# A change to a kernel

A Trainium2 kernel in raw Bass. Each change is traced through the code before it is run; then its result is given, and at the end why.

## The inputs

From the reference program:

~~~python
D_MODEL = 1024
BATCH = 1
SEQ = 1024
DEPTH = 2
DEC_BATCH = 8
DEC_SEQ = 1
PAST_LEN = 1024
PAGE_SIZE = 128
N_A = DEPTH // 2
N_B = DEPTH - N_A
M_HEADS = 4
M_DK = 128
M_DV = 256
M_CHUNK = 64
M_IN = 2 * M_HEADS * M_DK + 2 * M_HEADS * M_DV + 2 * M_HEADS
D_FF = 2816
CONV_W = 3
MLA_HEADS = 16
Q_LORA = 384
KV_LORA = 256
QK_NOPE = 64
QK_ROPE = 32
V_HEAD = 64
ROPE_THETA = 10000.0
Q_BLOCK = 128
ATT_SCALE = (QK_NOPE + QK_ROPE) ** -0.5
EPS = 1e-6
kernel_name = 'yoco_mlstm_mla_convffn_adaln_step'
~~~

## The kernel

This version passes the check below. Parts that the changes do not touch are left out, as marked.

~~~python
from contextlib import ExitStack, contextmanager
import concourse.bass as bass
from concourse import mybir
F32 = mybir.dt.float32
F32R = mybir.dt.float32r
I32 = mybir.dt.int32
ALU = mybir.AluOpType
ACT = mybir.ActivationFunctionType
AX = mybir.AxisListType
P = 128
D = 1024
KT = D // P
SEQ = 1024
NS = 8
NT = SEQ + NS
# ... lines 16 to 18 left out
DV = 256
NCK = SEQ // P
NF = 2816 // P
EPS = 1e-6
MH = 16
KVL = 256
ATT_SCALE = float(64 + 32) ** -0.5
# ... lines 26 to 28 left out
NMOD = 112
G_HEAD, GPH = 4, 3
# ... lines 31 to 36 left out
U_DQ = U_DKV + 3
U_PAIR = U_DQ + 3
# ... lines 39 to 49 left out
T_DKV = T_N2 + 1
T_DQ = T_DKV + 3
# ... lines 52 to 62 stand in the diff
    SPLIT_UNITS += [("heads", 2 * _i + 2)] if _i < PAIRS // 2 - 1 else []
    SPLIT_UNITS += [("out", _i, 1)]
SPLIT_UNITS = [("heads", 0)] + SPLIT_UNITS
# ... lines 66 to 96 left out
ATT_STEPS = [s for p in range(PAIRS) for s in pair_steps(p)]
ATT_STEPS += [("sums", MH - 1), ("convert", PAIRS - 1)] + [("out", PAIRS // 2 - 1, k) for k in range(KT)]
RING = [s for s in ATT_STEPS if s[0] not in ("samples", "product", "convert")]
AT = {s: k for k, s in enumerate(RING)}
class Steps:
    def __init__(self, eng, sem):
        self.eng, self.sem, self.base, self.k, self.i, self.per = eng, sem, 0, 0, None, 0
    def done(self, ins):
        ins.then_inc(self.sem, 1)
        self.k += 1
    def sync(self):
        at = self.base + self.k
        self.eng.wait_ge(self.sem, at if self.i is None else self.i * self.per + at)
    def link(self, ins):
        self.done(ins)
        self.sync()
    @contextmanager
    def loop(self, start, end, per):
        self.base += self.k - start * per
        self.k, self.per = 0, per
        with self.eng.Fori(start, end) as i:
            self.i = i
            yield i
            assert self.k == per, (self.k, per)
        self.base += end * per
        self.k, self.i = 0, None
# ... lines 123 to 125 left out
def program(nc, t, ctx):
    def sem(name):
        return ctx.enter_context(nc.semaphore(name))
    ps = ctx.enter_context(nc.psum_tensor("ps", [P, 8, 512], F32))
# ... lines 130 to 133 left out
    def flat(T, n, off=0):
        o = 1536 * (T % 2) + off
        return psf[:, o:o + n]
    START, LIMIT = 16512, 229344
    class Region:
        def __init__(self, at):
            self.at = at
        def __call__(self, name, shape, dt=F32):
            n = 4
            for d in shape[1:]:
                n *= d
            n = (n + 31) // 32 * 32
            out = nc.alloc_sbuf_tensor_at(name, shape, dt, offset=self.at)
            self.at += n
            assert self.at <= LIMIT, (name, self.at, LIMIT)
            return out
    R = Region(START)
# ... lines 151 to 154 left out
    araw = [R(f"ada_raw{j}", [P, KT, P]) for j in range(2)]
# ... lines 156 to 158 left out
    sel = R("ada_select", [P, NC9])
# ... lines 160 to 162 left out
    ident = R("ident", [P, P])
    ones = R("ones", [P, P])
    nsm = R("norm_samples", [P, KT, NS])
# ... lines 166 to 169 left out
    R = Region(BASE)
    hnh_m, hnl_m = R("hn_head_m", [P, KT, NT], F32R), R("hn_rest_m", [P, KT, NT], F32R)
    o_nbuf = R.at
    nbuf_m = R("norm_buf_m", [P, 4160])
    o_pair = R.at
    dm, p_ = R("decay", [P, NCK, P]), R("p_m", [P, SEQ])
    wk, qw = R("wk", [P, NCK, P]), R("qw", [P, SEQ])
    R.at = o_pair
    oh, ol = R("o_head", [P, 2, NT], F32R), R("o_rest", [P, 2, NT], F32R)
# ... lines 179 to 200 left out
    Q = Region(o_pair)
    g_, li, lf, m_ = (Q(n, [HEADS, NT]) for n in ("gate_g", "gate_li", "gate_lf", "gate_m"))
    Q = Region(o_hs)
    t3 = Q("gate_cols", [96, SEQ])
    rows = Q("gate_rows", [HEADS, 3, NT])
    Q = Region(o_bc + 4128)
    b_ = Q("gate_b", [HEADS, NT])
    Q = Region(o_bc + 8256)
    reset = Q("gate_reset", [HEADS, SEQ])
    nb = lambda t_, k, n=SEQ: t_[:, k * n:(k + 1) * n]
    M = dict(hnh=hnh_m, hnl=hnl_m, qT=nbuf_m[:, 0:NT], kT=nbuf_m[:, NT:2 * NT],
# ... lines 212 to 214 left out
             dm=dm, p=p_, wk=wk, qw=qw, oh=oh, ol=ol, hs=hs, va=va, bc=bc, cs=cs, caug=caug, ns=ns_,
             bs=bs, cols=cols, colh=colh, cmask=cmask, kiw=kiw, prod=prod, vs=vs, sd=sd, sh=sh,
             sq2=sq2, sv=sv, hv=hv, hd=hd, gh=gh, ghl=ghl, bg=bg, m0=m0, mp=mp, g=g_, li=li, lf=lf,
# ... lines 218 to 224 stand in the diff
    hi.append(R("w_hi2", [P, KT, P], F32R))
    lo.append(R("w_lo2", [P, KT, P], F32R))
    R = Region(o_va)
# ... lines 228 to 230 left out
    TOP = LIMIT - 2 * 4 * KT * P
    ada_rows.append(Region(TOP - 4096)("ada_rows_f", [P, 2, 512]))
    araw0 = Region(BASE)("ada_raw_start", [P, 4 * G_HEAD, KT, P])
    def ffn_buffers(n):
        R = Region(BASE)
        d = {}
        d["hnh"], d["hnl"] = R(f"hn_head_f{n}", [P, KT, NT], F32R), R(f"hn_rest_f{n}", [P, KT, NT], F32R)
        nbuf = R(f"norm_buf_f{n}", [P, 4096])
# ... lines 239 to 242 left out
        d["htmp"] = R(f"h_tmp{n}", [P, 2, NT])
        d["cw"], d["cwl"] = R(f"conv_w{n}", [P, NF, 4]), R(f"conv_w_now{n}", [P, 2, 4])
# ... lines 245 to 258 stand in the diff
    L["cos"], L["sin"] = R("cos", [P, NT]), R("sin", [P, NT])
# ... lines 260 to 266 stand in the diff
    nbuf_l = R("norm_buf_l", [P, 4 * NT])
    L["ckr"] = R("ck_raw", [P, 2, NT])
    L["sqt"] = nbuf_l[:, 3 * NT:4 * NT]
    acc_l = R("norm_acc_l", [P, NT])
    rstd_l = R("rstd_l", [P, NT])
    assert R.at <= TOP, (R.at, TOP)
    L["cqr"] = nbuf_l[:, 0:3 * NT].rearrange("p (j n) -> p j n", j=3)
# ... lines 274 to 284 stand in the diff
    N = dict(qsn=qsn, qsp=qsp)
    o_mask = R.at
# ... lines 287 to 290 left out
    o_att = R.at
# ... lines 292 to 295 left out
    N["pr"] = [R(f"p_later{e}", [P, SEQ - P]) for e in range(2)]
    N["ath"], N["atl"] = R("att_head", [P, 2, SEQ], F32R), R("att_rest", [P, 2, SEQ], F32R)
    assert R.at <= TOP, R.at
# ... lines 299 to 328 stand in the diff
    ones_ready = sem("ones_ready")
# ... lines 330 to 338 left out
    w_split = sem("w_split")
    w_head = sem("w_head")
    a_used = sem("a_used")
# ... lines 342 to 346 left out
    full = sem("full")
    sq_ready = sem("sq_ready")
    sq_used = sem("sq_used")
# ... lines 350 to 355 left out
    x_done = sem("x_done")
# ... lines 357 to 388 left out
    ring_full = sem("ring_full")
# ... lines 390 to 405 left out
    at_head = sem("at_head")
# ... lines 407 to 428 stand in the diff
    def ev(eng, T, i=0, tper=0):
        eng.wait_ge(free[T % 2], T // 2 + 1 + i * (tper // 2))
    def take(T, i=0, tper=0):
        if not (isinstance(i, int) and T // 2 + i * (tper // 2) == 0):
            nc.tensor.wait_ge(free[T % 2], T // 2 + i * (tper // 2))
    def load_unit(u, i=0, per=0, n=KT):
        if not (isinstance(i, int) and u + i * per < 2):
            nc.sync.wait_ge(w_split, u - 1 + i * per)
        at = u + i * per
        nc.sync.dma_start(raw[u % 2][:, 0:n, :], t["w_units"][bass.ds(at, 1), :, 0:n, :]
                          .rearrange("a p k c -> p (a k) c")).then_inc(w_loaded[u % 2], 16)
    def split_unit(u, i, per, free_fill, tper, n=KT):
# ... lines 441 to 444 left out
        pool.tensor_tensor(hi[s][:, 0:n, :], raw[u % 2][:, 0:n, :],
                           ones[:, :].unsqueeze(1).to_broadcast([P, n, P]), ALU.mult).then_inc(w_head, 1)
# ... lines 447 to 453 left out
    def load_ada(u, i=0, per=0):
        if not (isinstance(i, int) and u + i * per < 4 * G_HEAD + 2):
            nc.sync.wait_ge(a_used, u - 1 + i * per)
        at = u + i * per
        nc.sync.dma_start(araw[u % 2][:, :, :], t["ada_units"][bass.ds(at, 1)]
                          .rearrange("a p k c -> p (a k) c")).then_inc(a_loaded[u % 2], 16)
# ... lines 460 to 466 left out
    def pe_ada_unit(a, bank, w):
        for k in range(2):
            kt = 2 * a + k
# ... lines 470 to 494 left out
        at = 4 * g + i * (4 * per)
# ... lines 496 to 500 left out
        for p_, (w, v) in enumerate(((wh, xh), (wh, xl), (wl, xh))):
# ... lines 502 to 506 left out
    def pe_up(u, i, per, T, tper, xh, xl, wait_k=None, part_used=None):
# ... lines 508 to 510 left out
        for kt in range(KT):
# ... lines 512 to 518 left out
    def pe_up_two(u, T, xh, xl, wait_k, samples=0):
# ... lines 520 to 523 left out
        for kt in range(KT):
# ... lines 525 to 530 left out
    def pe_down(us, i, per, T, tper, tiles, tile_ready=None):
# ... lines 532 to 540 left out
    def dve_add_down(T, i, tper, gate, tmp):
        dve = nc.vector
        for m in range(KT):
# ... lines 544 to 550 left out
            dve.scalar_tensor_tensor(x[:, m, 2 * CH:SEQ], v[:, 2, 0:SEQ - 2 * CH], g,
                                     x[:, m, 2 * CH:SEQ], ALU.mult, ALU.add).then_inc(x_done, 1)
            dve.tensor_tensor(tmp[:, m, :], v[:, 2, SEQ - 2 * CH:CH], mod[:, gate + m, 1:NC9],
                              ALU.mult).then_inc(free[(T + m) % 2], 1)
        ev(dve, T + KT - 1, i, tper)
        dve.tensor_tensor(x[:, :, SEQ:NT], x[:, :, SEQ:NT], tmp[:, :, :], ALU.add)\
           .then_inc(x_done, 1)
    def act_squares(n, x_final, B):
        act = nc.scalar
        for k in range(KT):
            x_final(k)
# ... lines 562 to 570 stand in the diff
        return lambda k: nc.scalar.wait_ge(x_done, xd + k + 1)
    def pool_sum_squares(n, B):
        pool, acc, sq = nc.gpsimd, B["acc"], B["sq"]
        for k in range(1, KT - 1):
# ... lines 575 to 581 stand in the diff
        nc.vector.tensor_reduce(B["acc"][:, SEQ:NT], nsm[:, :, :].rearrange("p k s -> p s k"),
# ... lines 583 to 588 stand in the diff
        for a, b in SUMS[:2]:
# ... lines 590 to 596 stand in the diff
    def act_rstd(T, width, dst):
        act = nc.scalar
        A.link(act.activation(ln_now[:, :], ones[:, 0:1], ACT.Ln))
        fl(act, T)
        A.link(act.activation(dst, flat(T, NT), ACT.Ln, scale=1.0 / width, bias=eps[:, 0:1]))
        act.activation(dst, dst, ACT.Exp, scale=-0.5).then_inc(free[T % 2], 1)
    def dve_norm_out(n, T, gain, scale_tile, shift_tile, B, S, used=None, keep=False, between=None):
        dve = nc.vector
        hnh, hnl, xr, hf, rstd = B["hnh"], B["hnl"], B["xr"], B["hf"], B["rstd"]
# ... lines 606 to 633 left out
    def act_norm_out(n, shift_tile, B, used=None):
# ... lines 635 to 806 left out
        sp = nc.sync
# ... lines 808 to 936 left out
        qT, kT, vT, va, p_, wk, qw, ca, hs = (M[n] for n in ("qT", "kT", "vT", "va", "p", "wk", "qw", "caug", "hs"))
# ... lines 938 to 1187 left out
                dve.tensor_tensor(M["ol"][:, j, :], M["of"][:, j, :], M["oh"][:, j, :].bitcast(F32),
                                  ALU.subtract).then_inc(hho_ready, 1)
# ... lines 1190 to 1202 left out
    HALF = [slice(0, 64), slice(64, P)]
# ... lines 1204 to 1206 left out
    def ring_take(step):
        F = AT[step]
# ... lines 1209 to 1212 left out
    def emptied(eng, step):
        eng.wait_ge(ring_free[AT[step] % 3], AT[step] // 3 + 1)
# ... lines 1215 to 1251 left out
        for k, (tile, r) in enumerate(((N["ql"][0], AUG[0]), (N["kl"][0], AUG[0]), (N["qh"][1], slice(32, 64)),
                                       (N["kh"][1], slice(32, 64)))):
# ... lines 1254 to 1274 left out
                pool.tensor_tensor(N["ql"][e][ROT[e], :], N["rot"][ROT[e], 0:SEQ], N["qh"][e][ROT[e], :].bitcast(F32),
                                   ALU.subtract).then_inc(rot_rest, 1)
# ... lines 1277 to 1334 left out
        for r, T, sums in ((3, T_CKN, L["ck_sum"]), (4, T_QN, L["cq_sum"])):
# ... lines 1336 to 1376 left out
        T = T_DKV + 2
# ... lines 1378 to 1387 left out
        S.done(dve.tensor_copy(L["kps"][:, :], L["kpr"][64:96, SEQ:NT]))
# ... lines 1389 to 1393 left out
        S.link(dve.tensor_copy(L["cks"][:, :, :], L["ckr"][:, :, SEQ:NT]))
# ... lines 1395 to 1400 left out
        qh, ql, kh, kl = N["qh"], N["ql"], N["kh"], N["kl"]
# ... lines 1402 to 1470 left out
        def scores(h, j):
            step, e, p = ("scores", h, j), h % 2, h // 2
            if j == 0:
                emptied(pe, ("turn", h))
                emptied(pe, ("queries", p))
                emptied(pe, ("keys", p))
                pe.wait_ge(rot_rest, h + 1)
                if p == 0:
                    pe.wait_ge(rows_set, 3 + 5 * e)
                    pe.wait_ge(k_rot_rest, 2)
            ring_take(step)
            q0, r, tk = j * P, ROWS[e], slice(j * P, (j + 1) * P)
            w = SEQ - q0
            for p_, (a, b) in enumerate(((kh, qh), (kh, ql), (kl, qh))):
                for c in range(0, w, 512):
                    n = min(512, w - c)
                    pe.matmul(ring_slot(step, n, c), a[e][r, tk], b[e][r, q0 + c:q0 + c + n],
                              start=(p_ == 0), stop=(p_ == 2 and c > 0))
            pe.matmul(ring_slot(step, P), N["am_r"][:, :], N["id_r"][:, :], start=False, stop=True)\
              .then_inc(ring_full, 1)
        def product(h, j):
            e, p = h % 2, h // 2
            if j == 0:
                if h >= 2:
                    pe.wait_ge(o_free, h - 1)
                if e == 0:
                    pe.wait_ge(smp_act, 2 * p + 2)
                    pe.wait_ge(smp_dve, p + 1)
            if h % 4 == 0 and j % 2 == 0:
                emptied(pe, ("values", p // 2, j // 2))
            emptied(pe, ("scores", h, j))
            tiles = probabilities(N, h, j).rearrange("p (n q) -> p n q", q=P)
            c = P * (p % 2) + 64 * e
            for half in range(2):
                t0 = j + (j + half) % 2
                if t0 < NCK:
                    mm = pe.matmul(ps[HALF[half], 6 + e, (t0 // 2) * P:512], N["v"][:, j, c:c + 64],
                                   tiles[:, t0 - j::2, :], start=(j == 0), stop=(j == NCK - 2 + half))
            mm.then_inc(pv_done, 1)
# ... lines 1510 to 1559 left out
        def exps(h):
            for j in range(NCK):
                filled(act, ("scores", h, j))
                if j == 0:
                    if h >= 2:
                        filled(act, ("sums", h - 2))
                elif later(h, j) >= 2:
                    n = later(h, j) - 2
                    act.wait_ge(pv_done, 8 * (n // 7) + n % 7 + 2)
                    act.wait_ge(p_added, n + 1)
                act.activation(probabilities(N, h, j), ring_slot(("scores", h, j), SEQ - j * P), ACT.Exp)\
                   .then_inc(ring_free[AT["scores", h, j] % 3], 1)
# ... lines 1572 to 1597 left out
    def dve_attention(S, L, N):
        dve = nc.vector
        qh, ql, kh, kl = N["qh"], N["ql"], N["kh"], N["kl"]
# ... lines 1601 to 1653 left out
                ins = dve.tensor_tensor(kl[e][HALF[e], :], ring_slot(("keys", p))[HALF[e]],
                                        kh[e][HALF[e], :].bitcast(F32), ALU.subtract)
# ... lines 1656 to 1667 left out
                S.link(dve.tensor_tensor(N["qsp"][:, 2 * p + e, :], N["tas"][r, :], N["tbs"][r, :], ALU.add))
            dve.sem_inc(smp_dve, 1)
        def evict(step):
            F = AT.get(step)
            if step[0] == "max":
                _, h, qt = step
                filled(dve, step)
                dve.tensor_reduce(N["nm"][:, h % 2, qt:qt + 1], ring_slot(step, (qt + 1) * P), AX.X, ALU.max,
                                  negate=True).then_inc(ring_free[F % 3], 1)
# ... lines 1677 to 1710 left out
        evict(("sums", MH - 1))
        evict(("convert", PAIRS - 1))
        for m in range(KT):
# ... lines 1714 to 1797 stand in the diff
            mm = pe.transpose(ps[0:NS, 7, j * P:(j + 1) * P], L["cks"][:, j, :], ident[:, :])
# ... lines 1799 to 1892 stand in the diff
    @block.sync
    def _(sp):
        for dst, name in ((sc[:, 0:KT * NC9].rearrange("p (k c) -> p k c", c=NC9), "c"), (b_ada, "b_ada"), (gn, "gains"), (ident, "ident"), (cmask, "cmask"),
                          (reset, "reset"), (gf, "g_final"), (gh, "g_head"), (bg, "b_gates"), (m0, "state_m")):
            sp.dma_start(dst[tuple(slice(None) for _ in dst.shape)], t[name]).then_inc(s_const, 16)
        for k in range(KT):
            sp.dma_start(x[:, k, :], t["x"][:, k, :]).then_inc(x_loaded, 16)
        for u in range(4 * G_HEAD):
            sp.dma_start(araw0[:, u, :, :], t["ada_units"][u]).then_inc(a0_loaded[u // 4], 16)
        load_unit(U_GATES)
        sp_mlstm(M)
        for l, (n, F, U) in enumerate(((1, F0, U_FF0), (4, F1, U_FF1))):
# ... lines 1905 to 1912 stand in the diff
                    load_unit(U_DKV + k)
# ... lines 1914 to 1927 left out
    def _(pool):
# ... lines 1929 to 1931 left out
        pool_sum_squares(1, B1)
        pool_ffn(U_FF0, T_FF0, T_N1 - 1)
# ... lines 1934 to 1940 stand in the diff
    def _(act):
# ... lines 1942 to 1963 left out
        act.dma_start(t["kpe_out"], L["kpr"][64:96, :]).then_inc(out_done, 16)
# ... lines 1965 to 1972 stand in the diff
        act_squares(4, x_added(226), F1)
        act_rstd(T_N4, D, F1["rstd"][:, :])
    @block.tensor
    def _(pe):
# ... lines 1977 to 1987 left out
        pe_ffn(1, U_FF0, T_FF0, F0, G_FF)
        pe_total(2, 2, T_N2, B2)
# ... lines 1990 to 1996 stand in the diff
    def _(dve):
        S = Steps(dve, dve_step)
        dve.memset(eps[:, :], EPS).then_inc(ones_ready, 1)
        dve.memset(ones[:, :], 1.0).then_inc(ones_ready, 1)
# ... lines 2001 to 2010 left out
        dve.wait_ge(a_free, G_HEAD)
# ... lines 2012 to 2037 left out
def kernel(**a):
# ... lines 2039 to 2074 left out
    wuk, wuv = a["w_uk"].reshape(2, 128, 16, 64), a["w_uv"].reshape(2, 128, 16, 64)
# ... lines 2076 to 2134 left out
    t["row_scratch"] = nc.dram_tensor("row_scratch", (4, 3, 1032), _mybir.dt.float32, kind="Internal").ap()
# ... lines 2136 to 2141 left out
    kp = r["kpe_out"].T
# ... lines 2143 to 2149 left out
~~~

## The check

Each version is built for the chip and then run in the instruction-level simulator with its race detector on. The run must end, and the outputs must be finite and agree with the reference within bounds. A version can fail by a data race, a semaphore race, a deadlock, NaN or inf, wrong values, a read of memory that it has not written, or a refusal by the build. The simulator fills memory that was never written with NaN and refuses most reads of bytes that still belong to an earlier tile.

## Change 1, to the kernel above

~~~diff
--- before.py
+++ after.py
@@ -52,11 +52,15 @@
 T_CKN = T_DQ + 3
 T_QN = T_CKN + 1
 T_SAMP = T_QN + 1
-TPS = 4
-T_N3 = T_SAMP + NS * TPS
+GS = 4
+TURNS = [[("keys", b, s, a) for s in range(GS) for a in range(2)] + [("rotated", b)] for b in range(2)]
+SAMPLE_FILLS = [("q_latent",), ("q_turned",)] + TURNS[0] + [("scores", 0)] + TURNS[1][0:5] + [("probs", 0)] \
+    + TURNS[1][5:] + [("scores", 1), ("probs", 1)]
+TS = {name: T_SAMP + k for k, name in enumerate(SAMPLE_FILLS)}
+T_N3 = T_SAMP + len(SAMPLE_FILLS)
 T_FF1 = T_N3 + 1
 T_N4 = T_FF1 + FF_FILLS
-PER = {"dve_m": 34, "dve_z": 28}
+PER = {"dve_m": 34}
 PAIRS, SPLIT_UNITS = MH // 2, []
 for _i in range(PAIRS // 2):
     SPLIT_UNITS += [("values", _i, 0), ("values", _i, 1), ("heads", 2 * _i + 1), ("out", _i, 0)]
@@ -218,7 +222,7 @@
              m=m_, b=b_, t3=t3, rows=rows, reset=reset, tmp=tmp,
              act_per=22, dve_per=PER["dve_m"])
     B0 = dict(hnh=hnh_m, hnl=hnl_m, acc=acc_m, rstd=rstd_m,
-              sq=nbuf_m[:, 0:2048].rearrange("p (j n) -> p j n", j=2),
+              sq=[nbuf_m[:, 0:1024], nbuf_m[:, 1024:2048]],
               xr=nbuf_m[:, 0:2048].rearrange("p (j n) -> p j n", j=2),
               hf=nbuf_m[:, 2048:4096].rearrange("p (j n) -> p j n", j=2))
     R = Region(LIMIT - 2 * 4 * KT * P)
@@ -245,14 +249,15 @@
         d["cb"], d["cbl"] = R(f"conv_buf{n}", [P, NF, 2, NS]), R(f"conv_buf_now{n}", [P, 2, 2, NS])
         d["co"], d["keep"] = R(f"conv_out{n}", [P, NF, 10]), R(f"conv_keep{n}", [P, 2, 10])
         d["cv"], d["sil"] = nbuf[:, 0:NT], nbuf[:, NT:2 * NT]
-        d["sq"] = d["xr"] = nbuf[:, 0:2048].rearrange("p (j n) -> p j n", j=2)
+        d["sq"] = [nbuf[:, 0:1024], nbuf[:, 1024:2048]]
+        d["xr"] = nbuf[:, 0:2048].rearrange("p (j n) -> p j n", j=2)
         d["hf"] = nbuf[:, 2048:4096].rearrange("p (j n) -> p j n", j=2)
         d["tmp"] = tmp
         assert R.at <= TOP - 4096
         return d
     F0, F1 = ffn_buffers(0), ffn_buffers(1)
     R = Region(BASE)
-    B1 = dict(F0, sq=R("norm_squares_f0", [P, 2, SEQ]), acc=R("norm_sum_f0", [P, NT]))
+    B1 = dict(F0, sq=[R(f"norm_squares_f0{k}", [P, SEQ]) for k in range(2)], acc=R("norm_sum_f0", [P, NT]))
     R = Region(BASE)
     L = {}
     L["ckh"], L["ckl"] = R("ck_head", [P, 2, NT], F32R), R("ck_rest", [P, 2, NT], F32R)
@@ -260,7 +265,8 @@
     o_kpr = R.at
     L["kpr"] = R("k_rot", [P, NT])
     L["cks"], L["kps"] = R("ck_samples", [P, 2, NS]), R("k_rot_samples", [32, NS])
-    qsn, qsp = R("q_samples", [64, MH, NS]), R("q_rot_samples", [32, MH, NS])
+    L["pt"] = R("pages", [1, NS * NCK], I32)
+    qsn, qsp = R("q_samples", [64, MH + 3, NS]), R("q_rot_samples", [32, MH, NS])
     o_L = R.at
     hn_L = [R("hn_head_l", [P, KT, NT], F32R)]
     hn_L.append(R("hn_rest_l", [P, KT, NT], F32R))
@@ -274,11 +280,11 @@
     L["ck_sum"], L["cq_sum"] = acc_l[:, :], rstd_l[:, :]
     L["ta0"], L["tb0"] = acc_l, L["kpr"]
     BL = dict(hnh=hn_L[0], hnl=hn_L[1], acc=acc_l, rstd=rstd_l,
-              sq=nbuf_l[:, 0:2048].rearrange("p (j n) -> p j n", j=2),
+              sq=[nbuf_l[:, 0:1024], nbuf_l[:, 1024:2048]],
               xr=nbuf_l[:, 0:2048].rearrange("p (j n) -> p j n", j=2),
               hf=nbuf_l[:, 2048:4096].rearrange("p (j n) -> p j n", j=2))
     R = Region(o_L)
-    sq_l = R("norm_squares_l", [P, 2, SEQ])
+    sq_l = [R(f"norm_squares_l{k}", [P, SEQ]) for k in range(2)]
     B2 = dict(BL, sq=sq_l, acc=R("norm_sum_l", [P, NT]))
     R = Region(o_L)
     L["cqh"], L["cql"] = R("cq_head", [P, 3, NT], F32R), R("cq_rest", [P, 3, NT], F32R)
@@ -299,30 +305,42 @@
     N["att"] = araw[1][:, :, :].rearrange("p k c -> p (k c)")
     N["ta"], N["tb"] = L["sin"][0:64, 0:SEQ], araw[0][0:64, :, :].rearrange("p k c -> p (k c)")
     N["rot"] = L["kpr"]
-    R = Region(o_att)
     Z = {}
-    Z["wuk"], Z["wuv"] = R("w_uk_turned", [64, MH, KVL]), R("w_uv_plain", [P, 2, SEQ])
+    Q = Region(o_L)
+    o_wuk = Q.at
+    Z["wuk"], Z["wuv"] = Q("w_uk_turned", [64, MH, KVL]), Q("w_uv_plain", [P, 2, SEQ])
+    sq_f1 = [None, Q("norm_squares_f11", [P, SEQ])]
+    R = Region(Q.at)
     E = Region(BASE)
     sum_f1 = E("norm_sum_f1", [P, NT])
-    early = [(E(f"pages_ckv{j}", [P, NCK, KVL]), E(f"pages_kpe{j}", [P, NCK, 32])) for j in range(2)]
-    Z["pt"] = E("pages", [1, NS * NCK], I32)
+    halves = lambda at, name: [Region(o)(f"{name}{k}", [P, NCK // 2, KVL]) for k, o in enumerate(at)]
+    pages = [[halves((E.at + 8192 * s, E.at + 8192 * s + 4096), f"pages_early{s}_") for s in range(2)]]
+    E.at += 16384
+    o_kp = E.at
+    Z["kp"] = [E("pages_kpe0", [P, NCK, GS, 32]), Region(74112 + 4096)("pages_kpe1", [P, NCK, GS, 32])]
     assert E.at <= o_kpr
-    Z["kc"] = [early[j][0] for j in range(2)] + [R(f"pages_ckv{j}", [P, NCK, KVL]) for j in (2, 3)]
-    Z["kp"] = [early[j][1] for j in range(2)] + [R(f"pages_kpe{j}", [P, NCK, 32]) for j in (2, 3)]
-    Z["ckt"] = R("ck_rows", [NS, KVL])
-    Q = Region(o_L)
-    Z["cT"] = [R("keys_c0", [P, 2, SEQ + 1]), Q("keys_c1", [P, 2, SEQ + 1])]
-    Z["kT"] = [R("keys_rot0", [32, SEQ + 1]), Q("keys_rot1", [32, SEQ + 1])]
-    Z["pr"] = [R("probs0", [MH, SEQ + 1]), Q("probs1", [MH, SEQ + 1])]
-    Z["ql"] = R("q_latent", [P, 2, NS, MH])
-    Z["qb"], Z["qpb"] = R("q_latent_now", [P, 2, 2, MH]), R("q_rot_now", [32, 2, MH])
-    Z["prT"], Z["prn"] = R("probs_turned", [P, 2, NCK, MH]), R("prob_new", [NS, 2, MH])
-    Z["nm"], Z["rs"], Z["ri"] = R("z_neg_max", [MH, 2]), R("z_sum", [MH, 2]), R("z_inv", [MH, 2])
-    Z["ol"], Z["olT"] = R("o_latent", [MH, 2, KVL]), R("o_latent_turned", [P, 2, MH, NS])
-    Z["at"] = R("att_samples", [P, KT, NS])
-    Z["dve_per"] = PER["dve_z"]
-    B3 = dict(F1, sq=Q("norm_squares_f1", [P, 2, SEQ]), acc=sum_f1)
-    assert R.at <= TOP and Q.at <= o_mask, (R.at, TOP)
+    W0 = 49536
+    pages[0] += [halves((W0, W0 + 4096), "pages_raw"), halves((W0 + 8192, W0 + 16384), "pages_w0_")]
+    pages.append([halves((R.at + 8192 * s, R.at + 8192 * s + 4096), f"pages_late{s}_") for s in range(2)])
+    R.at += 16384
+    pages[1] += [halves((W0 + 12288, W0 + 20480), "pages_w1_"), halves((TOP, TOP + 4096), "pages_w2_")]
+    Z["kc"] = pages
+    Z["cT"] = [R(f"keys_c{s}", [P, 2, SEQ + 1]) for s in range(GS)]
+    o_kT = R.at
+    Z["kT"], Z["pr"] = R("keys_rot", [P, SEQ + 1]), R("probs", [P, SEQ + 1])
+    Z["prT"], Z["qx"] = R("probs_turned", [P, NCK, P]), R("q_latent_rows", [P, SEQ])
+    Z["ql"], Z["qr"] = R("q_latent", [P, 2, NS + 1, MH]), R("q_rot_now", [P, 32])
+    Z["ol"], Z["olT"] = R("o_latent", [P, KVL]), R("o_latent_turned", [P, 2, MH, NS])
+    Z["at"], Z["ckt"] = R("att_samples", [P, KT * NS + 24]), R("ck_rows", [NS, KVL])
+    Z["prn"], Z["pt"] = R("prob_new", [NS, P]), L["pt"]
+    Z["nm"], Z["rs"], Z["ri"] = R("z_neg_max", [P, 2]), R("z_sum", [P, 2]), R("z_inv", [P, 2])
+    assert R.at <= TOP, (R.at, TOP)
+    sq_f1[0] = Region(o_kT)("norm_squares_f10", [P, SEQ])
+    Z["wr"] = Z["pr"][:, 0:SEQ]
+    wo_half = Region(o_wuk)("w_o_first", [P, KT, 512])
+    wo_pairs = [Region(74112)("w_o_second0", [P, 2, 512]), Region(o_kpr)("w_o_second1", [P, 2, 512]),
+                Z["qx"][:, :].rearrange("p (k c) -> p k c", k=2), Region(o_kp)("w_o_second3", [P, 2, 512])]
+    B3 = dict(F1, sq=sq_f1, acc=sum_f1)
     yb = Region(BASE)("y_tiles", [P, KT, NT])
     s_const = sem("s_const")
     x_loaded = sem("x_loaded")
@@ -407,22 +425,23 @@
     at_rest = sem("at_rest")
     samp_w = sem("samp_w")
     pages_in = sem("pages_in")
-    kv_used = sem("kv_used")
     z_pe = sem("z_pe")
     z_dve = sem("z_dve")
-    z_qb = sem("z_qb")
-    z_pt = sem("z_pt")
-    z_ptc = sem("z_ptc")
+    z_new = sem("z_new")
+    z_nm = sem("z_nm")
+    z_pv = sem("z_pv")
     z_ol = sem("z_ol")
+    z_ot = sem("z_ot")
     z_olc = sem("z_olc")
-    z_ot = sem("z_ot")
-    z_nm = sem("z_nm")
+    z_rows = sem("z_rows")
+    z_sum = sem("z_sum")
+    wo_loaded = sem("wo_loaded")
     tables_in = sem("tables_in")
     w_loaded = [sem("w_loaded0"), sem("w_loaded1")]
     a_loaded = [sem("a_loaded0"), sem("a_loaded1")]
     a0_loaded = [sem(f"a0_loaded{g}") for g in range(G_HEAD)]
     free = [sem("free0"), sem("free1")]
-    kv_loaded = [sem(f"kv_loaded{j}") for j in range(4)]
+    kv_loaded = [[sem(f"kv_loaded{b}{s}") for s in range(GS)] for b in range(2)]
     A = Steps(nc.scalar, act_step)
     def fl(eng, T, i=0, tper=0):
         eng.wait_ge(full, T + 1 + i * tper)
@@ -562,9 +581,12 @@
             used = 6 * n + (0 if k < 2 else max(1, k - 2))
             if used:
                 act.wait_ge(sq_used, used)
-            act.activation(B["sq"][:, k % 2, :], x[:, k, 0:SEQ], ACT.Square).then_inc(sq_ready, 1)
+            act.activation(B["sq"][k % 2][:, :], x[:, k, 0:SEQ], ACT.Square).then_inc(sq_ready, 1)
+        if n != 3:
+            act_squares_samples(x_final)
+    def act_squares_samples(x_final):
         x_final(KT)
-        act.activation(nsm[:, :, :], x[:, :, SEQ:NT], ACT.Square).then_inc(sq_ready, 1)
+        nc.scalar.activation(nsm[:, :, :], x[:, :, SEQ:NT], ACT.Square).then_inc(sq_ready, 1)
     def x_in(k):
         nc.scalar.wait_ge(x_loaded, 16 * KT)
     def x_added(xd):
@@ -575,7 +597,7 @@
             pool.wait_ge(sq_ready, 9 * n + k + 1)
             if k > 1:
                 pool.wait_ge(sq_used, 6 * n + k - 1)
-            pool.tensor_tensor(acc[:, 0:SEQ], sq[:, 0, :] if k == 1 else acc[:, 0:SEQ], sq[:, k % 2, :],
+            pool.tensor_tensor(acc[:, 0:SEQ], sq[0][:, :] if k == 1 else acc[:, 0:SEQ], sq[k % 2][:, :],
                                ALU.add).then_inc(sq_used, 1)
     def dve_sum_samples(n, B):
         nc.vector.wait_ge(sq_ready, 9 * n + 9)
@@ -583,6 +605,9 @@
                                 AX.X, ALU.add).then_inc(ss_ready, 1)
     SUMS = [(0, 512), (512, SEQ), (SEQ, NT)]
     def pe_total(n, r, T, B):
+        pe_total_prompt(n, T, B)
+        pe_total_samples(r, T, B)
+    def pe_total_prompt(n, T, B):
         pe = nc.tensor
         pe.wait_ge(sq_used, 6 * n + 6)
         take(T)
@@ -590,7 +615,9 @@
             pe.matmul(flat(T, b - a, a), ones[:, :], B["acc"][:, a:b], start=True, stop=False)
         pe.wait_ge(sq_ready, 9 * n + 8)
         for a, b in SUMS[:2]:
-            pe.matmul(flat(T, b - a, a), ones[:, :], B["sq"][:, 1, a:b], start=False, stop=True)
+            pe.matmul(flat(T, b - a, a), ones[:, :], B["sq"][1][:, a:b], start=False, stop=True)
+    def pe_total_samples(r, T, B):
+        pe = nc.tensor
         pe.wait_ge(ss_ready, r + 1)
         pe.matmul(flat(T, NS, SEQ), ones[:, :], B["acc"][:, SEQ:NT], start=True, stop=True)\
           .then_inc(full, 1)
@@ -1714,84 +1741,37 @@
             evict(("out", PAIRS // 2 - 1, m))
     def sp_samples(Z):
         sp = nc.sync
-        def load(b, j):
+        def load(b, s):
             for g in range(NCK):
-                page = sp.value_load(Z["pt"][0:1, bass.ds(b * NCK + g, 1)], min_val=0, max_val=t["n_phys"] - 1)
-                sp.dma_start(Z["kc"][j][:, g, :], t["cache_ckv"][bass.ds(page, 1)]
-                             .rearrange("a p c -> p (a c)")).then_inc(kv_loaded[j], 16)
-                sp.dma_start(Z["kp"][j][:, g, :], t["cache_kpe"][bass.ds(page, 1)]
-                             .rearrange("a p c -> p (a c)")).then_inc(kv_loaded[j], 16)
+                k = (GS * b + s) * NCK + g
+                page = sp.value_load(Z["pt"][0:1, k:k + 1], min_val=0, max_val=t["n_phys"] - 1)
+                sp.dma_start(Z["kc"][b][s][g // 4][:, g % 4, :], t["cache_ckv"][bass.ds(page, 1)]
+                             .rearrange("a p c -> p (a c)")).then_inc(kv_loaded[b][s], 16)
+                sp.dma_start(Z["kp"][b][:, g, s, :], t["cache_kpe"][bass.ds(page, 1)]
+                             .rearrange("a p c -> p (a c)")).then_inc(kv_loaded[b][s], 16)
         sp.wait_ge(smp_dve, PAIRS)
+        sp.wait_ge(ring_full, AT["keys", PAIRS - 1] + 1)
+        sp.dma_start(Z["wuk"][:, :, :], t["w_ukT"]).then_inc(samp_w, 16)
+        sp.dma_start(Z["wuv"][:, :, :], t["w_uv"]).then_inc(samp_w, 16)
+        sp.wait_ge(w_split, U_PAIR + len(SPLIT_UNITS))
         sp.dma_start(Z["pt"][:, :], t["page_table"]).then_inc(pages_in, 16)
         sp.wait_ge(pages_in, 16)
-        for j in range(2):
-            load(j, j)
+        for s in range(GS):
+            load(0, s)
         sp.wait_ge(ring_full, len(RING))
-        sp.dma_start(Z["wuk"][:, :, :], t["w_ukT"]).then_inc(samp_w, 16)
-        sp.dma_start(Z["wuv"][:, :, :], t["w_uv"]).then_inc(samp_w, 16)
-        for j in range(2, 4):
-            load(j, j)
-        with sp.Fori(1, NS // 4) as i:
-            for j in range(4):
-                sp.wait_ge(z_ol, 4 * i + j - 3)
-                load(4 * i + j, j)
-    Z_OT = P + MH
-    Z_OL = Z_OT + 2 * MH
-    KVL16 = 16 * 2 * NCK
-    TS = 4 * TPS
-    def pe_two_sequences(hp, i, Z):
-        pe = nc.tensor
-        for j in range(2):
-            T = lambda k: T_SAMP + 8 * hp + 3 * j + k
-            kc, kp = Z["kc"][2 * hp + j], Z["kp"][2 * hp + j]
-            pe.wait_ge(kv_loaded[2 * hp + j], KVL16 + KVL16 * i)
-            for a in range(2):
-                take(T(a), i, TS)
-                for g in range(NCK):
-                    if a == 1 and g == NCK - 1:
-                        take(T(2), i, TS)
-                    mm = pe.transpose(flat(T(a), P, g * P), kc[:, g, a * P:(a + 1) * P], ident[:, :])
-                mm.then_inc(full, 1)
-            for g in range(NCK):
-                mm = pe.transpose(flat(T(2), P, g * P)[0:32], kp[:, g, :], ident[:, :])
-            mm.then_inc(full, 1)
-        for j in range(2):
-            T = T_SAMP + 8 * hp + 6 + j
-            pe.wait_ge(z_qb, 1 + j + 2 * hp + 4 * i)
-            take(T, i, TS)
-            if j == 0:
-                ev(pe, T_SAMP + 8 * hp + 1, i, TS)
-            cT, kT = Z["cT"][j], Z["kT"][j]
-            for (c0, c1) in ((0, 512), (512, 1024), (1024, 1025)):
-                o = flat(T, c1 - c0, c0)[0:MH]
-                pe.matmul(o, Z["qb"][:, j, 0, :], cT[:, 0, c0:c1], start=True, stop=False)
-                pe.matmul(o, Z["qb"][:, j, 1, :], cT[:, 1, c0:c1], start=False, stop=False)
-                mm = pe.matmul(o, Z["qpb"][:, j, :], kT[:, c0:c1], start=False, stop=True)
-            mm.then_inc(full, 1)
-        for j in range(2):
-            T, kc, pr = T_SAMP + 8 * hp + 6 + j, Z["kc"][2 * hp + j], Z["pr"][j]
-            ev(pe, T, i, TS)
-            for g in range(NCK):
-                pe.matmul(ps[:, 6 + j, g * MH:(g + 1) * MH], pr[:, g * P:(g + 1) * P],
-                          ident[0:MH, 0:MH], start=True, stop=True)
-            mm = pe.matmul(ps[0:NS, 6 + j, P:P + MH], pr[:, SEQ:SEQ + 1].to_broadcast([MH, NS]),
-                           ident[0:MH, 0:MH], start=True, stop=True)
-            mm.then_inc(z_pt, 1)
-        for j in range(2):
-            kc, o = Z["kc"][2 * hp + j], ps[0:MH, 6 + j, Z_OL:Z_OL + KVL]
-            pe.wait_ge(z_ptc, 1 + j + 2 * hp + 4 * i)
-            for g in range(NCK):
-                pe.matmul(o, Z["prT"][:, j, g, :], kc[:, g, :],
-                          start=(g == 0), stop=False)
-            mm = pe.matmul(o, Z["prn"][:, j, :], Z["ckt"][:, :], start=False, stop=True)
-            mm.then_inc(z_ol, 1)
-        for j in range(2):
-            pe.wait_ge(z_olc, 1 + j + 2 * hp + 4 * i)
-            for a in range(2):
-                o = Z_OT + a * MH
-                mm = pe.matmul(ps[:, 6 + j, o:o + MH], Z["ol"][:, j, a * P:(a + 1) * P],
-                               ident[0:MH, 0:MH], start=True, stop=True)
-            mm.then_inc(z_ot, 1)
+        for s in range(GS):
+            load(1, s)
+        fl(sp, TS["q_latent",])
+        for m in range(KT // 2):
+            sp.dma_start(wo_half[:, :, m * P:(m + 1) * P], t["ada_units"][NMOD + m]).then_inc(wo_loaded, 16)
+        fl(sp, TS["rotated", 0])
+        for m in range(KT // 2):
+            for k in range(4):
+                sp.dma_start(wo_pairs[k][:, :, m * P:(m + 1) * P], t["ada_units"][NMOD + 4 + m][:, 2 * k:2 * k + 2, :])\
+                  .then_inc(wo_loaded, 16)
+        sp.wait_ge(z_pv, 1)
+    QUARTER = [slice(32 * s, 32 * s + 32) for s in range(GS)]
+    Z_OT = KVL
     def pe_samples(Z, L, N):
         pe = nc.tensor
         for j in range(2):
@@ -1799,94 +1779,226 @@
         mm.then_inc(z_pe, 1)
         pe.wait_ge(samp_w, 32)
         pe.wait_ge(z_dve, 1)
+        T = TS["q_latent",]
+        take(T)
+        q_all = N["qsn"][:, :, :].rearrange("p h b -> p (h b)")
         for h in range(MH):
-            for j in range(2):
-                mm = pe.matmul(ps[:, 6, (j * MH + h) * NS:(j * MH + h + 1) * NS],
-                               Z["wuk"][:, h, j * P:(j + 1) * P], N["qsn"][:, h, :], start=True, stop=True)
-        mm.then_inc(z_pe, 1)
-        with pe.Fori(0, NS // 4) as i:
-            for hp in range(2):
-                pe_two_sequences(hp, i, Z)
-        pe.wait_ge(kv_used, NS)
+            mm = pe.matmul(flat(T, KVL, (h // 4) * KVL)[QUARTER[h % 4]], q_all[:, h * NS:h * NS + 32],
+                           Z["wuk"][:, h, :], start=True, stop=True)
+        mm.then_inc(full, 1)
+        ev(pe, T)
+        T = TS["q_turned",]
+        take(T)
+        for r in range(4):
+            for a in range(2):
+                mm = pe.transpose(flat(T, P, (4 * a + r) * P), Z["qx"][:, (2 * r + a) * P:(2 * r + a + 1) * P],
+                                  ident[:, :])
+        mm.then_inc(full, 1)
+        def keys(b, s, a):
+            T = TS["keys", b, s, a]
+            if a == 0:
+                pe.wait_ge(kv_loaded[b][s], 16 * 2 * NCK)
+            take(T)
+            for g in range(NCK):
+                mm = pe.transpose(flat(T, P, g * P), Z["kc"][b][s][g // 4][:, g % 4, a * P:(a + 1) * P], ident[:, :])
+            mm.then_inc(full, 1)
+        def rotated(b):
+            T = TS["rotated", b]
+            take(T)
+            for g in range(NCK):
+                mm = pe.transpose(flat(T, P, g * P), Z["kp"][b][:, g, :, :].rearrange("p s r -> p (s r)"), ident[:, :])
+            mm.then_inc(full, 1)
+        def scores(b):
+            T = TS["scores", b]
+            ev(pe, T - 2)
+            ev(pe, T - 1)
+            ev(pe, TS["q_turned",])
+            pe.wait_ge(z_new, b + 1)
+            take(T)
+            q_all = Z["ql"][:, :, :, :].rearrange("p a b h -> p a (b h)")
+            for (c0, c1) in ((0, 512), (512, 1024), (1024, 1025)):
+                for a in range(2):
+                    for s in range(GS):
+                        at = (GS * b + s) * MH
+                        pe.matmul(flat(T, c1 - c0, c0)[QUARTER[s]], q_all[:, a, at:at + 32],
+                                  Z["cT"][s][:, a, c0:c1], start=(a == 0), stop=False)
+                for s in range(GS):
+                    mm = pe.matmul(flat(T, c1 - c0, c0)[QUARTER[s]], Z["qr"][QUARTER[s], :],
+                                   Z["kT"][QUARTER[s], c0:c1], start=False, stop=True)
+            mm.then_inc(full, 1)
+        def probs(b):
+            T = TS["probs", b]
+            ev(pe, TS["scores", b])
+            take(T)
+            for g in range(NCK):
+                pe.transpose(flat(T, P, g * P), Z["pr"][:, g * P:(g + 1) * P], ident[:, :])
+            pe.matmul(flat(T, P, SEQ)[0:NS], Z["pr"][:, SEQ:SEQ + 1].to_broadcast([P, NS]), ident[:, :],
+                      start=True, stop=True).then_inc(full, 1)
+        def product(b):
+            ev(pe, TS["probs", b])
+            for g in range(NCK):
+                for s in range(GS):
+                    pe.matmul(ps[QUARTER[s], 6 + b, 0:KVL], Z["prT"][:, g, QUARTER[s]],
+                              Z["kc"][b][s][g // 4][:, g % 4, :], start=(g == 0), stop=False)
+            for s in range(GS):
+                mm = pe.matmul(ps[QUARTER[s], 6 + b, 0:KVL], Z["prn"][:, QUARTER[s]], Z["ckt"][:, :],
+                               start=False, stop=True)
+            mm.then_inc(z_pv, 1)
+        def o_turned(b):
+            pe.wait_ge(z_ol, b + 1)
+            for a in range(2):
+                mm = pe.transpose(ps[:, 6 + b, Z_OT + a * P:Z_OT + (a + 1) * P], Z["ol"][:, a * P:(a + 1) * P],
+                                  ident[:, :])
+            mm.then_inc(z_ot, 1)
+        for b in range(2):
+            for name in TURNS[b]:
+                if name == TURNS[1][5]:
+                    probs(0)
+                if name[0] == "keys":
+                    keys(*name[1:])
+                else:
+                    rotated(b)
+            if b == 1:
+                product(0)
+            scores(b)
+        o_turned(0)
+        probs(1)
+        product(1)
+        pe_total_prompt(3, T_N3, B3)
+        o_turned(1)
+        pe.wait_ge(z_olc, 2)
         for p_ in range(8):
             for a in range(2):
-                mm = pe.matmul(ps[:, 7, p_ * 16:p_ * 16 + 16], Z["wuv"][:, a, p_ * P:(p_ + 1) * P],
+                mm = pe.matmul(ps[:, 6, p_ * 16:p_ * 16 + 16], Z["wuv"][:, a, p_ * P:(p_ + 1) * P],
                                Z["olT"][:, a, 2 * p_:2 * p_ + 2, :].rearrange("p h b -> p (h b)"),
                                start=(a == 0), stop=(a == 1))
         mm.then_inc(z_pe, 1)
         pe.wait_ge(z_dve, 2)
+        pe.wait_ge(wo_loaded, 16 * (KT // 2) * 5)
+        for half in range(2):
+            for kt in range(KT):
+                w = wo_half[:, kt, :] if half == 0 else wo_pairs[kt // 2][:, kt % 2, :]
+                mm = pe.matmul(ps[QUARTER[kt % 4], 7 - half, :], Z["at"][:, kt * NS:kt * NS + 32], w,
+                               start=(kt < 4), stop=(kt >= 4))
+            mm.then_inc(z_pe, 1)
+        pe.wait_ge(z_rows, 2)
         for m in range(KT):
-            u = NMOD + m
-            pe.wait_ge(a_loaded[u % 2], (u // 2 + 1 - 2 * G_HEAD) * 16)
-            for kt in range(KT):
-                mm = pe.matmul(ps[:, 6, m * NS:(m + 1) * NS], araw[u % 2][:, kt, :], Z["at"][:, kt, :],
-                               start=(kt == 0), stop=(kt == KT - 1))
-            mm.then_inc(a_used, 1)
+            mm = pe.matmul(ps[:, 7, m * NS:(m + 1) * NS], Z["wr"][:, m * P:(m + 1) * P], sel[:, 0:NS],
+                           start=True, stop=True)
+        mm.then_inc(z_sum, 1)
+    def turned_copy(eng, name, Z):
+        T = TS[name]
+        fl(eng, T)
+        dst = Z["kT"][:, 0:SEQ] if name[0] == "rotated" else Z["cT"][name[2]][:, name[3], 0:SEQ]
+        ins = eng.tensor_copy(dst, flat(T, SEQ)) if eng is nc.vector else eng.activation(dst, flat(T, SEQ), ACT.Copy)
+        ins.then_inc(free[T % 2], 1)
     def act_samples(Z):
         act = nc.scalar
-        c = lambda T, a, i, dst, src: (fl(act, T, i, TS),
-                                       act.activation(dst, src, ACT.Copy).then_inc(free[T % 2], 1))
-        with act.Fori(0, NS // 4) as i:
-            for hp in range(2):
-                for j in range(2):
-                    T = lambda k: T_SAMP + 8 * hp + 3 * j + k
-                    for a in range(2):
-                        c(T(a), a, i, Z["cT"][j][:, a, 0:SEQ], flat(T(a), SEQ))
-                    c(T(2), 2, i, Z["kT"][j][:, 0:SEQ], flat(T(2), SEQ)[0:32])
-                for j in range(2):
-                    T = T_SAMP + 8 * hp + 6 + j
-                    act.wait_ge(z_nm, 1 + j + 2 * hp + 4 * i)
-                    act.activation(Z["pr"][j][:, :], flat(T, SEQ + 1)[0:MH], ACT.Exp, bias=Z["nm"][:, j:j + 1],
-                                   accum_out=Z["rs"][:, j:j + 1]).then_inc(free[T % 2], 1)
+        def exps(b):
+            T = TS["scores", b]
+            act.wait_ge(z_nm, b + 1)
+            act.activation(Z["pr"][:, :], flat(T, SEQ + 1), ACT.Exp, bias=Z["nm"][:, b:b + 1],
+                           accum_out=Z["rs"][:, b:b + 1]).then_inc(free[T % 2], 1)
+        act.wait_ge(sq_used, 6 * 3 + 6)
+        for b in range(2):
+            if b:
+                fl(act, TS["scores", 0])
+            for k, name in enumerate(TURNS[b]):
+                if k % 2 == 0:
+                    turned_copy(act, name, Z)
+                if b and k == 0:
+                    exps(0)
+            if b:
+                ev(act, TS["probs", 0])
+                exps(1)
+        act.wait_ge(z_pe, 3)
+        act.activation(Z["wr"][:, 0:512], ps[:, 7, :], ACT.Copy).then_inc(z_rows, 1)
     def dve_samples(S, Z, L, N):
         dve = nc.vector
+        dve.wait_ge(ring_full, len(RING))
+        S.done(dve.memset(N["qsn"][:, MH:MH + 3, :], 0.0))
+        S.done(dve.memset(Z["ql"][:, :, NS, :], 0.0))
+        S.done(dve.memset(Z["qr"][:, :], 0.0))
+        S.done(dve.memset(Z["at"][:, KT * NS:], 0.0))
         dve.wait_ge(z_pe, 1)
         S.link(dve.tensor_copy(Z["ckt"][:, :], ps[0:NS, 7, 0:KVL]))
         dve.sem_inc(z_dve, 1)
+        T = TS["q_latent",]
+        fl(dve, T)
+        dve.tensor_copy(Z["qx"][:, :], flat(T, SEQ)).then_inc(free[T % 2], 1)
+        T = TS["q_turned",]
+        fl(dve, T)
+        v = flat(T, SEQ).rearrange("p (a h w) -> p a h w", a=2, h=MH)[:, :, :, 0:NS]
+        S.done(dve.tensor_copy(Z["ql"][:, 0, 0:NS, :].rearrange("p b h -> p h b"), v[:, 0]))
+        dve.tensor_copy(Z["ql"][:, 1, 0:NS, :].rearrange("p b h -> p h b"), v[:, 1]).then_inc(free[T % 2], 1)
+        def new_keys(b):
+            for s in range(GS):
+                at = GS * b + s
+                S.done(dve.tensor_copy(Z["qr"][QUARTER[s], 0:MH].unsqueeze(2), N["qsp"][:, :, at:at + 1]))
+                S.done(dve.tensor_copy(Z["cT"][s][:, :, SEQ:SEQ + 1], L["cks"][:, :, at:at + 1]))
+                S.done(dve.tensor_copy(Z["kT"][QUARTER[s], SEQ:SEQ + 1], L["kps"][:, at:at + 1]))
+            S.sync()
+            dve.sem_inc(z_new, 1)
+        def maximum(b):
+            T = TS["scores", b]
+            fl(dve, T)
+            dve.tensor_reduce(Z["nm"][:, b:b + 1], flat(T, SEQ + 1), AX.X, ALU.max, negate=True).then_inc(z_nm, 1)
+        def turned_probs(b):
+            T = TS["probs", b]
+            fl(dve, T)
+            if b:
+                dve.wait_ge(z_pv, 1)
+            S.done(dve.tensor_tensor(Z["prn"][:, :].rearrange("p (s h) -> p s h", s=GS),
+                                     flat(T, P, SEQ)[0:NS].rearrange("p (s h) -> p s h", s=GS),
+                                     ident[0:NS, GS * b:GS * b + GS].unsqueeze(2).to_broadcast([NS, GS, 32]),
+                                     ALU.mult))
+            S.link(dve.reciprocal(Z["ri"][:, b:b + 1], Z["rs"][:, b:b + 1]))
+            dve.tensor_copy(Z["prT"][:, :, :].rearrange("p g h -> p (g h)"), flat(T, SEQ)).then_inc(free[T % 2], 1)
+        def latent_out_(b):
+            dve.wait_ge(z_pv, b + 1)
+            if b:
+                dve.wait_ge(z_ot, 1)
+            dve.tensor_scalar(Z["ol"][:, :], ps[:, 6 + b, 0:KVL], Z["ri"][:, b:b + 1], None, ALU.mult)\
+               .then_inc(z_ol, 1)
+        def turned_out(b):
+            dve.wait_ge(z_ot, b + 1)
+            v = ps[:, 6 + b, Z_OT:Z_OT + KVL].rearrange("p (a s w) -> p a s w", a=2, s=GS)[:, :, :, 0:MH]
+            for a in range(2):
+                ins = dve.tensor_copy(Z["olT"][:, a, :, GS * b:GS * b + GS].rearrange("p h s -> p s h"), v[:, a])
+                if a:
+                    ins.then_inc(z_olc, 1)
+                else:
+                    S.done(ins)
+        dve.wait_ge(sq_used, 6 * 3 + 6)
+        for b in range(2):
+            if b:
+                maximum(0)
+                new_keys(1)
+            else:
+                new_keys(0)
+            for k, name in enumerate(TURNS[b]):
+                if k % 2:
+                    turned_copy(dve, name, Z)
+                if b and k == 4:
+                    turned_probs(0)
+        latent_out_(0)
+        maximum(1)
+        turned_out(0)
+        turned_probs(1)
+        latent_out_(1)
+        turned_out(1)
         dve.wait_ge(z_pe, 2)
-        S.link(dve.tensor_copy(Z["ql"][:, :, :, :], ps[:, 6, 0:KVL].rearrange("p (a h b) -> p a b h", a=2, h=MH)))
-        with S.loop(0, NS // 4, Z["dve_per"]) as i:
-            for hp in range(2):
-                for j in range(2):
-                    b = 4 * i + 2 * hp + j
-                    S.done(dve.tensor_copy(Z["qb"][:, j, :, :].unsqueeze(2), Z["ql"][:, :, bass.ds(b, 1), :]))
-                    S.done(dve.tensor_copy(Z["qpb"][:, j, :].unsqueeze(2), N["qsp"][:, :, bass.ds(b, 1)]))
-                    S.done(dve.tensor_copy(Z["cT"][j][:, :, SEQ:SEQ + 1], L["cks"][:, :, bass.ds(b, 1)]))
-                    S.done(dve.tensor_copy(Z["kT"][j][:, SEQ:SEQ + 1], L["kps"][:, bass.ds(b, 1)]))
-                    S.sync()
-                    dve.sem_inc(z_qb, 1)
-                for j in range(2):
-                    T = T_SAMP + 8 * hp + 6 + j
-                    fl(dve, T, i, TS)
-                    dve.tensor_reduce(Z["nm"][:, j:j + 1], flat(T, SEQ + 1)[0:MH], AX.X, ALU.max, negate=True)\
-                       .then_inc(z_nm, 1)
-                for j in range(2):
-                    dve.wait_ge(z_pt, 1 + j + 2 * hp + 4 * i)
-                    S.done(dve.tensor_copy(Z["prT"][:, j, :, :].rearrange("p g h -> p (g h)"),
-                                           ps[:, 6 + j, 0:P]))
-                    S.link(dve.tensor_scalar(Z["prn"][:, j, :], ps[0:NS, 6 + j, P:P + MH],
-                                             ident[0:NS, bass.ds(4 * i + 2 * hp + j, 1)], None, ALU.mult))
-                    dve.sem_inc(z_ptc, 1)
-                    ev(dve, T_SAMP + 8 * hp + 6 + j, i, TS)
-                    S.link(dve.reciprocal(Z["ri"][:, j:j + 1], Z["rs"][:, j:j + 1]))
-                for j in range(2):
-                    dve.wait_ge(z_ol, 1 + j + 2 * hp + 4 * i)
-                    dve.tensor_scalar(Z["ol"][:, j, :], ps[0:MH, 6 + j, Z_OL:Z_OL + KVL], Z["ri"][:, j:j + 1],
-                                      None, ALU.mult).then_inc(z_olc, 1)
-                for j in range(2):
-                    dve.wait_ge(z_ot, 1 + j + 2 * hp + 4 * i)
-                    dve.tensor_copy(Z["olT"][:, :, :, bass.ds(4 * i + 2 * hp + j, 1)],
-                                    ps[:, 6 + j, Z_OT:Z_OL].rearrange("p (a h o) -> p a h o", a=2, o=1))\
-                       .then_inc(kv_used, 1)
-        dve.wait_ge(z_pe, 3)
-        v = ps[:, 7, 0:P].rearrange("p (k e b) -> p k e b", e=2, b=NS)
+        v = ps[:, 6, 0:P].rearrange("p (k e b) -> p k e b", e=2, b=NS)
+        at = Z["at"][:, 0:KT * NS].rearrange("p (k b) -> p k b", b=NS)
         for e in range(2):
             r = slice(64 * e, 64 * e + 64)
-            S.done(dve.tensor_copy(Z["at"][r, :, :], v[r, :, e, :]))
+            S.done(dve.tensor_copy(at[r], v[r, :, e, :]))
         S.sync()
         dve.sem_inc(z_dve, 1)
-        dve.wait_ge(a_used, NMOD + KT)
-        S.link(dve.tensor_tensor(nsm[:, :, :], ps[:, 6, 0:KT * NS].rearrange("p (k b) -> p k b", b=NS),
+        dve.wait_ge(z_pe, 4)
+        dve.tensor_copy(Z["wr"][:, 512:1024], ps[:, 6, :]).then_inc(z_rows, 1)
+        dve.wait_ge(z_sum, 1)
+        S.link(dve.tensor_tensor(nsm[:, :, :], ps[:, 7, 0:KT * NS].rearrange("p (k b) -> p k b", b=NS),
                                  mod[:, MODL + GT1:MODL + GT1 + KT, 1:NC9], ALU.mult))
         dve.tensor_tensor(x[:, :, SEQ:NT], x[:, :, SEQ:NT], nsm[:, :, :], ALU.add).then_inc(x_done, 1)
     block = ctx.enter_context(nc.Block())
@@ -1905,8 +2017,6 @@
             if l == 1:
                 sp_mla()
                 sp_samples(Z)
-                for m in range(KT):
-                    load_ada(NMOD + m)
             sp_ffn(U, G_FF if l == 0 else None, l, F)
             if l == 0:
                 for k in range(2):
@@ -1934,7 +2044,7 @@
         pool_sum_squares(2, B2)
         pool_mla(L, N)
         pool_sum_squares(3, B3)
-        pool.wait_ge(ring_full, len(RING))
+        pool.wait_ge(z_pv, 2)
         pool_ffn(U_FF1, T_FF1, None)
         pool_sum_squares(4, F1)
     @block.scalar
@@ -1965,8 +2075,9 @@
         act.dma_start(N["amask"][:, :], t["amask"]).then_inc(tables_in, 16)
         act.wait_ge(out_done, 16 * 6)
         act_attention(L, N)
+        act_squares(3, lambda k: emptied(act, ("out", PAIRS // 2 - 1, k)), B3)
         act_samples(Z)
-        act_squares(3, lambda k: emptied(act, ("out", PAIRS // 2 - 1, k)) if k < KT else act.wait_ge(x_done, 136), B3)
+        act_squares_samples(lambda k: act.wait_ge(x_done, 136))
         act_rstd(T_N3, D, F1["rstd"][:, :])
         act_norm_out(4, MODL + SH2, F1)
         act_ffn(4, 1, T_FF1, F1)
@@ -1990,7 +2101,7 @@
         pe_latent(BL, L)
         pe_attention(L, N)
         pe_samples(Z, L, N)
-        pe_total(3, 5, T_N3, B3)
+        pe_total_samples(5, T_N3, B3)
         pe_ffn(4, U_FF1, T_FF1, F1, None)
         pe_total(4, 6, T_N4, F1)
     @block.vector
~~~

### Trace

1. Hunks in order.
- Fill table: 32 sample fills become the named list; `PER["dve_z"]` goes.
- `sq` becomes a list of two tiles in B0, F, B1, BL, B2 and B3.
- `L["pt"]` is added and `qsn` grows to `[64, 19, 8]`.
- Z is laid out again: pages over `raw`, `hi`/`lo`, `araw` and TOP, with four `cT` and packed `kT`, `pr`, `prT`. `wo_half` and `wo_pairs` are new.
- Semaphores: `kv_used`, `z_qb`, `z_pt`, `z_ptc` go; `z_new`, `z_pv`, `z_rows`, `z_sum`, `wo_loaded` come; `kv_loaded` is 2x4.
- Squares and totals split into prompt and samples.
- The sp, PE, ACT and DVE sample code is rewritten without loops.
- Blocks: the `load_ada` calls go, pool waits `z_pv` 2, `act_squares(3)` moves ahead of `act_samples`.

2. Fill order. `TURNS[b]` has 9 entries, so the list has 2+9+1+5+1+4+2 = 24, even like 32. PE order: q_latent, q_turned, nine turns, scores 0, five turns, probs 0 at `TURNS[1][5]`, four turns, scores 1, probs 1. This matches the list, with one `full` increment per fill.

3. Can the evictors deadlock? Put scores 0 at fill c. Turn 1.0 is c+1 and needs rotated 0 (c-1), freed by ACT. Turn 1.1 is c+2 and needs c, freed by `exps(0)`, which ACT issues after its k=0 copy; that exp needs `z_nm` 1 from `maximum(0)`, which DVE issues before its b=1 turns. probs 0 is c+6 and needs c+4, DVE's k=3 copy. Turn 1.5 is c+7 and needs c+5, ACT's k=4. DVE's `if b and k == 4` puts `turned_probs(0)` ahead of k=5. Scores 1 is c+11 and needs c+9. No cycle appears. Each same-parity fill waits for the previous one's free, so ACT and DVE increments cannot swap.

4. Is `cT` overwritten while scores 0 reads it? ACT has `fl(act, TS["scores", 0])` and DVE has the same wait in `maximum(0)` before `new_keys(1)` and the copies. `ev(pe, T - 1)` and `ev(pe, T - 2)` cover both parities, hence all earlier turns. `z_new` follows `S.sync()`, which also covers the first `ql` copy. `pr` is rewritten only after `ev(act, TS["probs", 0])`; `prT` and `prn` only after `z_pv` 1. Closed.

5. Shapes and unwritten columns. Head 15 takes `q_all` columns 120:152 of 19*8 = 152; the tail is memset. For scores, `at` reaches 112, so 112:144 of 9*16 = 144, with slot NS memset. `at` is 64+24 = 88 wide, and kt=7 takes 56:88. `qr` is memset whole, then columns 0:16 are written. q_turned block (2r+a) goes to (4a+r)*128, so head 4r+q lands at (a, h, w) as the view reads it. The memsets are drained by the `S.link` before `z_dve` 1. No NaN source shows.

6. PSUM. Scores use chunks 0:512, 512:1024 and 1024:1025 in three banks; each quadrant starts at a=0. The Trainium skill's PSUM page makes the zero region the bank times the written quadrants, so one quadrant's start leaves the others' bits. The `qr` matmuls sit in different row tiles but write different quadrants; that page reports the collision for one bank and quadrant. Product uses columns 0:256 of bank 6+b. The transposes into 256:512 follow `z_ol`, after DVE has read. Wuv in bank 6 follows `z_olc` 2. Halves use banks 7 then 6; half 0 follows DVE's read of bank 7, half 1 follows `z_dve` 2. The final sums in bank 7 follow `z_rows` 2, after both readers.

7. `olT` copy a=0 increments only `dve_step`, while PE waits on `z_olc` from a=1. Is the first copy ordered? The VectorE queue is strict FIFO by the Trainium skill's PSUM page, and that page gives the next operation no early start past the pipeline in ordinary order; but the skill also warns that the flush is not a visibility fence for a following read. Here the reader is PE, behind the later copy's completion increment. A late first write would have to finish after a second write of the same length in one in-order pipe. This closes as low risk.

8. Counts. `z_pe` reaches 1 at ckt, 2 at wuv, 3 and 4 at the halves; DVE waits 1, 2, 4 and ACT waits 3. `wo_loaded` gets 4+16 DMAs, 320, and the wait is 16*4*5 = 320. `kv_loaded` gets 16 DMAs, 256, and the wait is 16*2*8. `sq_ready` for n=3 is 35 after the eight squares, as `pe_total_prompt` needs; the ninth comes from `act_squares_samples`.

9. Reuse of pages. `wo_half` (16384 bytes) covers `wuk` exactly, after q_latent is full. `qx` and `o_kp` are reloaded after rotated 0 is full, past their readers. Raw pages are read by `product(0)`, and sp waits `z_pv` 1 before `sp_ffn`. The `hi`/`lo` pages are read by product 0 and 1, and pool waits `z_pv` 2. The early page in slot 0 of `hi`/`lo` lands while the last out units are still read; 24 split units put those in two slots, the remaining one being heads 7, whose readers precede the `keys` and `smp_dve` waits if the omitted split line gives it slot 0. That line is left out.

10. `sq_f1[0]` lies at `o_kT`, and ACT writes it after out k=0 while later outs still read `ath`/`atl`. Do they overlap? `o_kT` is o_L + 24576+4096+16384+4*8224 = o_L + 77952. `ath` and `atl` end the attention region, but lines 287 to 295 are left out, so the address cannot be formed. For `kT` itself the reuse closes: ACT and DVE both wait `sq_used` 24, and PE afterwards reads only `sq[1]`, which sits outside `kT`.

11. Space. From o_kT: 4128+4128+4096+4096+1152+128+1024+1024+352+1024+512+96 = 21760, so the end is o_L + 99712, against TOP 221152. BASE is hidden, so no total can be formed.

12. The dropped `load_ada` calls also held sp until nearly the end. `sp_ffn` now starts after `z_pv` 1, and its conv-weight loads could meet live Z tiles if it has no wait of its own. Its body is left out, so no printed line shows an overlap in time.

13. Weighing. No printed line fails. The riskiest new access is the rewrite of `cT` and `pr` across the two batches, closed by `fl(act, TS["scores", 0])`, `maximum(0)` and `ev(act, TS["probs", 0])`. What remains is a possible data race in overlays whose addresses or waits are hidden (steps 9, 10, 12). The forecast is a pass, with a data race as the main alternative.

Verdict before the run: it passes the check (chance of passing: 64 in 100).

### Result

The version passed the check. It also gave the right result on a Trainium2 chip.

## Why change 1 passed

A near version failed with a data race:

~~~text
RaceCondition: Single-core race (core 0)
WRITE(pages_233) without proper synchronization with prior op READ(att_rest_195) which is PE instruction #10671, but this WRITE is only synchronized with PE instructions through #10661. The current op is SDMA packets on HWDGE queue of SP (qSPDynamicHW) engines 0 (#302 on engine 0).
Prior Instruction I-10977 :  PE Matmult out=[dt.float32@ps_set+2560:[[4096, 128], [1, 512]]] in=[dt.float32r@att_rest_195_set+1536:[[2048, 128], [1, 512]], dt.float32r@w_hi2_115_set+128:[[1024, 128], [1, 128]]] start_tensor_calc=False stop_tensor_calc=False tile_size=(128, 128) tile_position=(0, 0) 
[cut]
~~~

From that version to this one:

~~~diff
--- before.py
+++ after.py
@@ -266,4 +266,5 @@
     L["kpr"] = R("k_rot", [P, NT])
     L["cks"], L["kps"] = R("ck_samples", [P, 2, NS]), R("k_rot_samples", [32, NS])
+    L["pt"] = R("pages", [1, NS * NCK], I32)
     qsn, qsp = R("q_samples", [64, MH + 3, NS]), R("q_rot_samples", [32, MH, NS])
     o_L = R.at
@@ -332,5 +333,5 @@
     Z["ol"], Z["olT"] = R("o_latent", [P, KVL]), R("o_latent_turned", [P, 2, MH, NS])
     Z["at"], Z["ckt"] = R("att_samples", [P, KT * NS + 24]), R("ck_rows", [NS, KVL])
-    Z["prn"], Z["pt"] = R("prob_new", [NS, P]), R("pages", [1, NS * NCK], I32)
+    Z["prn"], Z["pt"] = R("prob_new", [NS, P]), L["pt"]
     Z["nm"], Z["rs"], Z["ri"] = R("z_neg_max", [P, 2]), R("z_sum", [P, 2]), R("z_inv", [P, 2])
     assert R.at <= TOP, (R.at, TOP)
@@ -1753,5 +1754,4 @@
         sp.dma_start(Z["wuk"][:, :, :], t["w_ukT"]).then_inc(samp_w, 16)
         sp.dma_start(Z["wuv"][:, :, :], t["w_uv"]).then_inc(samp_w, 16)
-        sp.wait_ge(ring_full, AT["out", PAIRS // 2 - 1, 0] + 1)
         sp.wait_ge(w_split, U_PAIR + len(SPLIT_UNITS))
         sp.dma_start(Z["pt"][:, :], t["page_table"]).then_inc(pages_in, 16)
~~~

The place that could most easily break is the page table load. It is issued by `sp.dma_start(Z["pt"][:, :], t["page_table"])` while the last `out` steps may still run. It holds because `Z["pt"]` is now `L["pt"]`, allocated between `k_rot_samples` and `q_samples`. That is below `o_L`, while `att_rest` and the part of the `Z` overlay that held the table lie above it.

In the near version the table was `R("pages", ...)` after `prob_new`, inside the overlay. The message names the pair: a write of `pages_233` against PE instruction #10671 reading `att_rest_195`, with the write ordered only through #10661. The SP wait there, `ring_full` up to `("out", PAIRS // 2 - 1, 0)`, covers the first of the eight last `out` steps. #10671 likely belongs to a later one.

The deciding rule comes from the message and the code: a DMA into reused bytes must be ordered after the last read of them, not the first of several. The new version moves the table off those bytes, so that wait can go. The early pages still wait on the last `keys` step and on `w_split` through the last of `SPLIT_UNITS`. The second batch waits for `len(RING)`.

The trace in hindsight. The forecast was right. Step 13 decided it, having found no failing line. The trace lists `L["pt"]` but never examines where the page table lies, which is where the near version broke, so the pass is only partly explained.

Step 7 is false: "gives the next operation no early start past the pipeline". The VectorE page says "A next op that is not held starts earlier", and the PSUM page has no such statement.

Steps 9, 10, 11 and 12 rested on left-out lines; the simulator pass settles 9, 10 and 12 there, and step 11 is settled in the build by `assert R.at <= TOP`. The near message also bounds step 10: `pages` began at `o_L` + 99616, so `att_rest` starts above `o_L` + 91424 and `att_head` above `o_L` + 83232. `sq_f1[0]` ends at `o_L` + 82048, below both. The sums 77952 and 21760, and the counts 24, 35 and 320, recount correctly.

To carry over. When a buffer loaded early is placed in an overlay of a phase that is still running, check that the load waits for the last reader of those bytes, not the first of several steps; or see that the buffer lies outside the overlay, as `L["pt"]` does here.
